# A change to a kernel

A Trainium2 kernel in raw Bass. Each change is traced through the code before it is run; then its result is given, and at the end why.

## The inputs

From the reference program:

~~~python
D_MODEL = 2048
BATCH = 1
SEQ = 256
DEPTH = 1
CHUNK = 64
N_MIXERS = 2
EPS = 1e-6
GLA_HEADS = 4
GLA_KEY_WIDTH = D_MODEL // 2
GLA_VAL_WIDTH = D_MODEL
GLA_DK = GLA_KEY_WIDTH // GLA_HEADS
GLA_DV = GLA_VAL_WIDTH // GLA_HEADS
GLA_GATE_RANK = 16
GLA_GATE_TEMP = 16.0
GLA_IN_WIDTH = 2 * GLA_KEY_WIDTH + 2 * GLA_VAL_WIDTH + GLA_GATE_RANK
S5_WIDTH = D_MODEL // 2
S5_GROUP = 16
S5_GROUPS = S5_WIDTH // S5_GROUP
S5_STATE = 64
S5_DT_MIN = 1e-3
S5_DT_MAX = 1e-1
S5_EIG_CLIP = -1e-4
MLP_HIDDEN = 4 * D_MODEL
N_HEADS = 8
HEAD_DIM = 128
ATTN_W = N_HEADS * HEAD_DIM
MOBA_BLOCK = 256
MOBA_TOPK = 3
MOBA_QCHUNK = 64
N_BUCKETS = 32
MAX_DISTANCE = 128
LRU_W = D_MODEL // 2
LRU_BLOCKS = 8
LRU_BW = LRU_W // LRU_BLOCKS
LRU_CONV = 4
LRU_C = 8.0
SC_W = D_MODEL // 2
SC_CONV = 3
D_FF = 4 * D_MODEL
N_BRANCH = 3
IN_SPLITS = (ATTN_W, ATTN_W, ATTN_W, LRU_W, LRU_W, SC_W, SC_W, SC_W, N_BRANCH * D_MODEL)
N_IN = sum(IN_SPLITS)
_drawn_inputs = setup_inputs
def setup_inputs(seed=0):
    out = dict(first_inputs(seed))
    for name, value in second_inputs(seed + 1).items():
        if name != "x":
            out[name + "_2"] = value
    return out
def setup_inputs(seed=0):
    import zlib
    import numpy as np
    out = dict(_drawn_inputs(seed))
    spreads = {}
    factors = {'gla_o_norm': 5.062,
     'mlp_norm': 2.989,
     'norm_mix_g_2': 2.793,
     'gate_b_2': 8.0,
     'rel_table_2': 6.578,
     'lru_ba_2': 64.0,
     'lru_bx_2': 28.693,
     'norm_mlp_g_2': 11.793,
     'final_g_2': 7.798,
     'lru_conv_b_2': 7.747}
    for name, (base, spread) in spreads.items():
        noise = np.random.default_rng([zlib.crc32(name.encode()), seed]).standard_normal(out[name].shape)
        drawn = base * np.exp(spread * noise) if base else spread * noise
        out[name] = __import__('jax').numpy.asarray(drawn.astype(out[name].dtype))
    for name, factor in factors.items():
        out[name] = (out[name] * factor).astype(out[name].dtype)
    return out
~~~

## The kernel

This version passes the check below. Parts that the changes do not touch are left out, as marked.

~~~python
from contextlib import ExitStack, contextmanager
import numpy as np
import concourse.bass as bass
from concourse import mybir
F32 = mybir.dt.float32
F32R = mybir.dt.float32r
ALU = mybir.AluOpType
ACT = mybir.ActivationFunctionType
AX_X = mybir.AxisListType.X
P = 128
T = 256
TT = T // P
D = 2048
KT = D // P
NB = 256
UK = 4
SLOTS = 4
PAIRS = KT // 2
EPS = 1e-6
HEADS, DK, DV, CHUNK = 4, 256, 512, 64
NCH = T // CHUNK
KEYW, VALW, RANK, TEMP = 1024, 2048, 16, 16.0
# ... lines 23 to 29 left out
BW = 3 * P
# ... lines 31 to 41 left out
PAIR0 = {"x1": 0, "gr": 8, "xm1": 16, "h1": 24, "x2": 56, "ya": 64, "yb": 64, "yc": 68, "mix": 72,
         "xm2": 80, "h2": 88}
FINAL0 = PAIR0["h2"] + 32
FUN0 = {"gr": 0, "br": 8, "gate": 12}
ROWS = {}
# ... lines 47 to 50 left out
    ROWS[_n] = (_r, _k)
    _r += _k
ROWS_A = _r
# ... lines 54 to 56 left out
    ROWS[_n] = (_r, _k)
    _r += _k
ROWS_B = _r - P
CHUNK_PAIRS = [(0, 1), (0, 2), (0, 3), (1, 2), (1, 3), (2, 3)]
class Steps:
    def __init__(self, eng, sem):
        self.eng, self.sem, self.n, self.count = eng, sem, 0, 0
    def done(self, ins):
        ins.then_inc(self.sem, 1)
        self.n, self.count = self.n + 1, self.count + 1
        self.eng.wait_ge(self.sem, self.n)
# ... lines 68 to 85 left out
def build(nc, a, out, scratch):
    ctx = ExitStack()
    top = [4352]
    def at(name, shape, dt=F32, offset=None):
        size = -(-int(np.prod(shape[1:])) * 4 // 32) * 32
        if offset is None:
            offset = top[0]
            top[0] += size
        return nc.alloc_sbuf_tensor_at(name, shape, dt, offset=offset)
    KB = 1024
    raw = at("raw", [P, SLOTS, UK, NB])
    wsp = at("wsp", [P, SLOTS, UK, 2, NB], F32R)
    xs = at("xs", [P, KT, 2, T], F32R)
    arena_h = top[0]
    hs = at("hs", [P, KT, 2, T], F32R)
    xres = at("xres", [P, KT, T])
# ... lines 102 to 106 left out
    arena_m = top[0]
    mn = at("mn", [P, LKT, T])
    xtok = at("xtok", [P, TT, D], offset=arena_z)
    vtok = at("vtok", [P, TT, VALW], offset=arena_z)
    kT = at("kT", [P, 8, T], offset=arena_z + 16 * KB)
# ... lines 112 to 132 left out
    ytok = at("ytok", [P, TT, D], offset=arena_z)
    corr = at("corr", [P, 2, 2, T])
    z = at("z", [P, 2, T])
    h = at("h", [P, 2, T])
    fo = at("fo", [P, 2, T])
    xpad = at("xpad", [P, 2, T + CONV - 1])
    sq = at("sq", [P, 2, 2, T])
    ssq = at("ssq", [P, 2, 2, T])
    rstd = at("rstd", [P, T])
# ... lines 142 to 147 stand in the diff
    ones = at("ones", [P, P])
    cst = at("cst", [P, 2])
    gmix = at("gmix", [P, KT])
    c8 = at("c8", [P, LKT])
    lam_t = at("lam_t", [P, 3, LKT])
    segm = at("segm", [P, LKT, T], offset=arena_g)
    dec = at("dec", [P, 6, LKT])
    btot = at("btot", [P, NCH, LKT])
    glow = at("glow", [RANK, T], offset=arena_g + 12 * KB)
# ... lines 157 to 166 left out
    acc = psum("acc", [P, 2, 2, 2, T])
    flat = [psum(f"misc{i}", [P, 2 * T]) for i in range(4)]
    M = [m[:].rearrange("p (a b) -> p a b", a=2) for m in flat]
    def sem(name):
        return ctx.enter_context(nc.semaphore(name))
    raw_landed = [sem(f"raw_landed{i}") for i in range(SLOTS)]
    hi_done, lo_done, unit_used = sem("hi_done"), sem("lo_done"), sem("unit_used")
    corr_ready, main_read = sem("corr_ready"), sem("main_read")
    value_ready, hi_ready, split_done = sem("value_ready"), sem("hi_ready"), sem("split_done")
    f_in, f_out = sem("f_in"), sem("f_out")
    sq_ready, ssq_done, norm_mm = sem("sq_ready"), sem("ssq_done"), sem("norm_mm")
    std_done, rstd_done, ssq_clear = sem("std_done"), sem("rstd_done"), sem("ssq_clear")
    x_landed = [sem(f"x_landed{q}") for q in range(4)]
    par_landed, wg_landed, tab_landed = sem("par_landed"), sem("wg_landed"), sem("tab_landed")
    const_done, zero_done, table_ready = sem("const_done"), sem("zero_done"), sem("table_ready")
    gain_landed, par_mm, par_done, x_mm = sem("gain_landed"), sem("par_mm"), sem("par_done"), sem("x_mm")
    bias_mm, bias_copied, bias_out, skew_landed = (sem("bias_mm"), sem("bias_copied"),
                                                   sem("bias_out"), sem("skew_landed"))
    bias_free = sem("bias_free")
    wg_hi, wg_ready, glow_mm, glow_corr, glow_done = (sem("wg_hi"), sem("wg_ready"), sem("glow_mm"),
# ... lines 187 to 193 stand in the diff
                                                  sem("o_mm"), sem("o_copied"))
    osum_done, onorm_mm, ostd_done = sem("osum_done"), sem("onorm_mm"), sem("ostd_done")
    qk_mm, attn_max, attn_exp, attn_ready = (sem("qk_mm"), sem("attn_max"), sem("attn_exp"),
                                             sem("attn_ready"))
    at_mm, at_copied, pv_mm, ya_hi, ya_done = (sem("at_mm"), sem("at_copied"), sem("pv_mm"),
                                               sem("ya_hi"), sem("ya_done"))
    qkv_ready, xc_ready, wax_landed = sem("qkv_ready"), sem("xc_ready"), sem("wax_landed")
    ga_mm, gx_mm, ga_act, gx_act = sem("ga_mm"), sem("gx_mm"), sem("ga_act"), sem("gx_act")
    lru_v, lru_s, lru_done, lam_in, lam_out = (sem("lru_v"), sem("lru_s"), sem("lru_done"),
                                               sem("lam_in"), sem("lam_out"))
    y_mm, y_copied, y_scaled, out_done = sem("y_mm"), sem("y_copied"), sem("y_scaled"), sem("out_done")
    act_steps, dve_steps, pool_steps = sem("act_steps"), sem("dve_steps"), sem("pool_steps")
    def prm(name, j=0, n=1):
        r = ROWS[name][0] + j
        return par[:, bass.ds(r, n)] if not isinstance(r, int) else par[:, r:r + n]
# ... lines 209 to 222 left out
        go(up, 0, 0, first=True)
# ... lines 224 to 263 left out
    def _(sp):
        def load(w, row, col, rnd, slot, free=False):
            src = w[bass.ds(row, UK * P), bass.ds(col, NB)].rearrange("(t p) n -> p t n", p=P)
            if not free and not (isinstance(rnd, int) and rnd == 0):
                sp.wait_ge(lo_done, SLOTS * (rnd - 1) + slot + 1)
            sp.dma_start(raw[:, slot], src).then_inc(raw_landed[slot], 16)
        def loop(lo, hi, _):
            return sp.Fori(lo, hi)
# ... lines 272 to 288 stand in the diff
        straight_walk(GLA_A + ["go"], straight)
        def up(c, i, b, rnd, g, first=False):
            block_load(w_up[0], c * D + i * NB, rnd)
        def down(c, i, b, rnd, g, last=False):
            for u in range(4):
                load(w_up[1], c * D + UK * P * u, i * NB, rnd, u)
        w_up = (a["mlp_w_up"], a["mlp_w_down"])
        mlp_walk(loop, "m1", up, down)
        sp.wait_ge(bias_out, 16)
        sp.wait_ge(o_mm, HEADS)
        for hd in range(AH):
            src = scratch[hd * P * BW + P - 1:hd * P * BW + P - 1 + P * (BW - 1)]
            sp.dma_start(skew[:, hd], src.rearrange("(p n) -> p n", n=BW - 1)[:, 0:T]).then_inc(skew_landed, 16)
        def straight2(name, i, b, rnd, g):
            w, col = w_cols[name]
            block_load(a[w], col + i * NB, rnd)
            if (name, i) == ("k", 0):
                sp.wait_ge(unit_used, SLOTS * ROUND0["q"])
                for k, g in enumerate(("lru_wa_2", "lru_wx_2")):
                    sp.dma_start(wax[:, k], a[g].rearrange("g p n -> p g n")).then_inc(wax_landed, 16)
# ... lines 309 to 322 left out
        for j in range(TT):
            for half in range(2):
                sp.wait_ge(y_scaled, 2 * j + half + 1)
                sp.dma_start(out[j * P:(j + 1) * P, half * 1024:half * 1024 + 1024],
                             ytok[:, j, half * 1024:half * 1024 + 1024]).then_inc(out_done, 16)
        sp.wait_ge(out_done, 64)
    @block.gpsimd
    def _(pool):
        own = Steps(pool, pool_steps)
        own.done(pool.memset(ident[:], 0.0))
        pool.affine_select(out=ident[:], in_=ident[:], compare_op=ALU.not_equal, fill=1.0, base=0,
                           pattern=[[-1, P]], channel_multiplier=1).then_inc(const_done, 1)
        pool.memset(ones[:], 1.0).then_inc(const_done, 1)
        pool.memset(cst[:, 0:1], EPS).then_inc(const_done, 1)
        pool.memset(cst[:, 1:2], 1.0).then_inc(const_done, 1)
        for norm in range(5):
# ... lines 339 to 354 stand in the diff
                pool.memset(xpad[:], 0.0).then_inc(zero_done, 1)
                own.done(pool.memset(segm[:], 1.0))
                first = segm[:].rearrange("p k (c s) -> p k c s", s=CHUNK)[:, :, :, 0:1]
                pool.memset(first, 0.0).then_inc(zero_done, 1)
                pool.wait_ge(zero_done, 3)
# ... lines 360 to 364 left out
    def _(pe):
        def loop(lo, hi, _):
            return pe.Fori(lo, hi)
        def gemm(b, units, g, x, ready, k0=0, tokens_out=False, mid=None, before=None, mid_unit=2):
            if not (isinstance(b, int) and b < 2):
                pe.wait_ge(main_read, b - 1)
            for u, (rnd, slot) in enumerate(units):
                if before:
                    before(u)
                pe.wait_ge(lo_done, SLOTS * rnd + slot + 1)
                for s, v in ready(u):
                    pe.wait_ge(s, v)
                for t in range(UK):
                    k = UK * u + t
                    start, stop = k == 0, (u == len(units) - 1 and t == UK - 1)
                    for j in range(2):
                        cols = slice(j * P, j * P + P)
                        if tokens_out:
                            pe.matmul(acc[:, g, j], x[:, k0 + k, 0, cols], wsp[:, slot, t], start=start,
                                      stop=False, skip_group_check=True)
                            ins = pe.matmul(acc[:, g, j, 1], x[:, k0 + k, 1, cols], wsp[:, slot, t, 0],
                                            start=False, stop=stop, skip_group_check=True)
                        else:
                            pe.matmul(acc[:, g, j], wsp[:, slot, t, 0, cols], x[:, k0 + k], start=start,
                                      stop=False, skip_group_check=True)
                            ins = pe.matmul(acc[:, g, j, 1], wsp[:, slot, t, 1, cols], x[:, k0 + k, 0],
                                            start=False, stop=stop, skip_group_check=True)
                ins.then_inc(unit_used, 1)
                if mid and u == mid_unit:
# ... lines 394 to 401 stand in the diff
                        ins = pe.matmul(M[0][:, k], ones[:], ssq[:, k, j], start=(j == 0), stop=(j == 1),
                                        skip_group_check=True)
                ins.then_inc(norm_mm, 1)
            return run
        def split_upto(base):
            return lambda u: [(split_done, base + 2 * (u + 1))]
        pe.wait_ge(const_done, 2)
# ... lines 409 to 429 stand in the diff
                if i:
                    pe.wait_ge(bias_copied, i)
                else:
                    pe.wait_ge(gate_min, 2)
                    pe.wait_ge(gate_abs, 2)
# ... lines 435 to 453 stand in the diff
                    pe.wait_ge(gate_abs, 1)
                for f in range(4):
                    ft = 4 * (i - 2) + f
                    ins = pe.matmul(M[2 + f // 2][:, f % 2], wgu[:, ft * P:(ft + 1) * P], glow[:],
                                    start=True, stop=True, skip_group_check=True)
# ... lines 459 to 477 left out
            if 2 <= step <= 5:
# ... lines 479 to 485 left out
                for dv in range(4):
# ... lines 487 to 489 left out
                    ins = pe.matmul(M[2 + dv // 2][:, dv % 2, P:T], vtok[:, 1, vals], scores_sb[:, hd % 2, 1, P:T],
                                    start=False, stop=True, skip_group_check=True)
                ins.then_inc(o_mm, 1)
            if 3 <= step <= 6:
                hd = step - 3
                pe.wait_ge(osum_done, hd + 1)
                if hd:
                    pe.wait_ge(ostd_done, hd)
                for j in range(2):
                    ins = pe.matmul(M[0][:, 0], ones[:], osq[:, j], start=(j == 0), stop=(j == 1),
# ... lines 500 to 506 stand in the diff
        straight_walk(GLA_A, straight)
        def out_proj(name, x, base):
            r0, b0 = ROUND0[name], BLOCK0[name]
            with pe.Fori(0, 4) as p:
                for g in range(2):
                    gemm(b0 + 2 * p + g, units_of(r0 + 2 * p + g, 0, 4), g, x, split_upto(base))
        out_proj("go", hs, PAIR0["gr"])
        def mlp(name, x_base, h_base, norm_no, final):
            def up(c, i, b, rnd, g, first=False):
                gemm(b, units_of(rnd, 0, 4), g, xs, split_upto(x_base),
                     mid=norm(norm_no) if first and g == 0 else None)
            def down(c, i, b, rnd, g, last=False):
                gemm(b, units_of(rnd, 0, 4), g, hs, split_upto(h_base + 8 * c))
                if last and final:
                    y_transpose(i)
            mlp_walk(loop, name, up, down)
# ... lines 523 to 529 stand in the diff
                for j in range(TT):
                    ins = pe.transpose(M[1][:, j, t * P:(t + 1) * P], h[:, t, j * P:(j + 1) * P], ident[:])
            ins.then_inc(y_mm, 1)
        mlp("m1", PAIR0["xm1"], PAIR0["h1"], 1, False)
        def hooks2(name, i):
            if (name, i) == ("k", 0):
                pe.wait_ge(rstd_done, 4)
                for j in range(TT):
                    ins = pe.transpose(M[2][:, j, 0:P], rstd[:, j * P:(j + 1) * P], ident[:])
                ins.then_inc(rcol_mm, 1)
# ... lines 540 to 543 left out
            if s < AH:
# ... lines 545 to 548 left out
                pe.matmul(flat[1][:, P:BW], q2[:, s, P:T], k2[:, s, :], start=True, stop=True,
                          skip_group_check=True).then_inc(qk_mm, 1)
# ... lines 551 to 557 left out
            if 2 <= s <= AH + 1:
# ... lines 559 to 562 left out
                pe.matmul(M[3][:, 0], v2[:, 0, hd * AD:(hd + 1) * AD], attnT[:, 0:T], start=True, stop=False,
                          skip_group_check=True)
                pe.matmul(M[3][:, 0, P:T], v2[:, 1, hd * AD:(hd + 1) * AD], attnT[:, T:BW], start=False,
                          stop=True, skip_group_check=True).then_inc(pv_mm, 1)
            if 4 <= s < 12:
# ... lines 568 to 572 left out
                elif li:
                    pe.wait_ge(gx_act, li)
                for j in range(2):
                    ins = pe.matmul(M[0][:, j], wax[:, kind, 2 * li + j], xc[:, 2 * li + j], start=True, stop=True,
                                    skip_group_check=True)
                ins.then_inc(gx_mm if kind else ga_mm, 1)
        def straight2(name, i, b, rnd, g):
            mid = norm(2, two=True) if (name, i) == ("q", 0) else None
# ... lines 581 to 583 left out
        def mix(j, n, b, rnd, first, units, g):
            if j % 2 == 0:
                gemm(b, units_of(rnd, first, units), g, xs, lambda u: [])
            else:
                x, k0 = ((hs, 0), (hs, LKT), (ycs, 0))[j // 2]
                gemm(b, units_of(rnd, first, units), g, x,
                     lambda u: [(split_done, PAIR0["mix"])] + ([(ya_done, AH)] if j == 1 else []), k0=k0)
        mix_walk(loop, mix)
# ... lines 592 to 598 stand in the diff
                                stop=(k == 1), skip_group_check=True)
        ins.then_inc(norm_mm, 1)
    def look_ahead(rnd, first, n):
        return units_of(rnd + 1, first, n)
    def is_past_end(rnd):
        return isinstance(rnd, int) and rnd >= ROUNDS
    @block.scalar
    def _(act):
        own = Steps(act, act_steps)
# ... lines 608 to 610 left out
        def split_hi(rnd, slot):
            if is_past_end(rnd):
                return
            act.wait_ge(raw_landed[slot], 16 * (rnd + 1))
            if not (isinstance(rnd, int) and rnd == 0):
                act.wait_ge(unit_used, SLOTS * (rnd - 1) + slot + 1)
            act.activation(wsp[:, slot, :, 0], raw[:, slot], ACT.Copy).then_inc(hi_done, 1)
        def evac(b, rnd, first, n, g):
            ahead = look_ahead(rnd, first, n)
            for r, s in ahead[:-1]:
                split_hi(r, s)
            r, s = units_of(rnd, first, n)[-1]
            act.wait_ge(unit_used, SLOTS * r + s + 1)
# ... lines 624 to 634 stand in the diff
                    ins = act.activation(sq[:, 1, j], kt_of(xres, 2 * i + j), ACT.Square, scale=prm(gain, 2 * i + j))
            ins.then_inc(sq_ready, 1)
        def function(no, func, biases=None):
            act.wait_ge(f_in, no + 1)
            if biases is None:
                act.activation(fo[:], z[:], func).then_inc(f_out, 1)
            else:
                for j in range(2):
                    ins = act.activation(fo[:, j], z[:, j], func, bias=biases[j])
                ins.then_inc(f_out, 1)
        def std(n):
            act.wait_ge(norm_mm, n + 1)
            act.activation(rtmp[:], M[0][:, 0], ACT.Sqrt, scale=1.0 / D, bias=cst[:, 0:1]).then_inc(std_done, 1)
            if n == 2:
# ... lines 649 to 660 stand in the diff
                act.activation(bias_rows[:, i], flat[3][:, 0:BW], ACT.Copy).then_inc(bias_copied, 1)
            if (name, i) == ("gq", 0):
                act.wait_ge(bias_copied, AH)
                act.dma_start(scratch.rearrange("(h p n) -> p h n", h=AH, p=P), bias_rows[:]).then_inc(bias_out, 16)
            if (name, i) == ("gk", 0):
                act.wait_ge(wg_landed, 32)
                act.wait_ge(zero_done, 1)
                act.activation(wgs[:, :, 0, 0:RANK], wg_raw[:], ACT.Copy).then_inc(wg_hi, 1)
            if (name, i) == ("gk", 1):
                act.wait_ge(glow_mm, 1)
                act.activation(fo[0:RANK, 0], M[1][0:RANK, 1], ACT.Copy).then_inc(glow_corr, 1)
# ... lines 672 to 680 left out
            if (name, i) == ("gv", 4):
                own.done(act.activation(lam_t[:, 0], prm("lru_lambda_2", 0, LKT), ACT.Abs))
                act.activation(lam_t[:, 1], lam_t[:, 0], ACT.Exp, scale=-1.0).then_inc(lam_in, 1)
            if (name, i) == ("gv", 0):
                act.wait_ge(gate_abs, 2)
                own.done(act.activation(lat[:], lat[:], ACT.Exp, scale=-1.0))
                act.activation(lat[:], lat[:], ACT.Ln, bias=cst[:, 1:2]).then_inc(gate_ln, 1)
            if (name, i) == ("gv", 3):
                act.wait_ge(suffix_done, 1)
                act.activation(lat[:], lat[:], ACT.Exp, scale=1.0 / TEMP).then_inc(suffix_exp, 1)
                act.wait_ge(dec_diff, 1)
                act.activation(dec[:], dec[:], ACT.Exp, scale=1.0 / TEMP).then_inc(dec_done, 1)
# ... lines 693 to 702 left out
            if 3 <= step <= 6:
                hd = step - 3
                act.wait_ge(onorm_mm, hd + 1)
                act.activation(rtmp[:], M[0][:, 0], ACT.Sqrt, scale=1.0 / DV, bias=cst[:, 0:1]).then_inc(ostd_done, 1)
            if 2 <= step <= 5:
                hd = step - 2
                act.wait_ge(o_mm, hd + 1)
                if hd:
                    act.wait_ge(onorm_mm, hd)
                for k in range(2):
                    act.activation(osb[:, 4 * hd + 2 * k:4 * hd + 2 * k + 2], M[2 + k], ACT.Copy)
# ... lines 714 to 722 stand in the diff
                    act.wait_ge(bias_out, 16)
                emit(PAIR0["gr"] + i, hs, i)
            gla_hooks(name, i)
        straight_walk(GLA_A, gla)
        def out_proj(name, pairs0, norm_no):
            with own.loop(0, 4, 0) as p:
                for g in range(2):
                    i = 2 * p + g
                    evac(BLOCK0[name] + i, ROUND0[name] + i, 0, 4, g)
# ... lines 732 to 749 left out
        def l2_hooks(name, i):
# ... lines 751 to 754 left out
            def weights():
                act.wait_ge(attn_max, s + 1)
                act.activation(attn[:, 0:P], attn[:, 0:P], ACT.Exp, bias=amax[:, 0:1], accum_out=asum[:, 0:1])
                act.activation(attn[:, P:BW], attn[:, P:BW], ACT.Exp, bias=amax[:, 1:2],
                               accum_out=asum[:, 1:2]).then_inc(attn_exp, 1)
            if 1 <= s <= AH:
# ... lines 761 to 763 left out
                act.activation(attnT[:], flat[2][:, 0:BW], ACT.Copy).then_inc(at_copied, 1)
            if 2 <= s <= AH + 1:
                act.wait_ge(pv_mm, s - 1)
                act.activation(hs[:, s - 2, 0], M[3][:, 0], ACT.Copy).then_inc(ya_hi, 1)
# ... lines 768 to 777 left out
            if 6 <= s <= 12 and s % 2 == 0:
                li = (s - 6) // 2
                act.wait_ge(lru_s, li + 1)
                act.activation(lru_u[:], lru_t[:], ACT.Sqrt, scale=-0.25).then_inc(lru_v, 1)
            if 4 <= s < 12 and s % 2:
# ... lines 783 to 789 left out
                ins.then_inc(gx_act, 1)
# ... lines 791 to 796 left out
                act.activation(gate_a[:], lru_a[:], ACT.Square).then_inc(lru_v, 1)
# ... lines 798 to 810 left out
        def mix(j, n, b, rnd, first, units, g):
            evac(b, rnd, first, units, g)
            if j % 2 == 0:
                function(FUN0["gate"] + 3 * n + j // 2, ACT.Sigmoid,
                         [prm("gate_b_2", (j // 2) * KT + 2 * n + k) for k in range(2)])
            if j == 5:
                emit(PAIR0["mix"] + n, mixs, n)
        mix_walk(loop, mix)
        out_proj("lo", PAIR0["xm2"], 3)
        def y_copy(i):
            if isinstance(i, int) and i == 0:
                return
# ... lines 823 to 829 stand in the diff
        y_copy(PAIRS)
        act.wait_ge(norm_mm, 5)
        act.activation(rcol[:], M[0][:, 0, 0:4:2], ACT.Sqrt, scale=1.0 / D, bias=cst[:, 0:1]).then_inc(std_done, 1)
    @block.vector
    def _(dve):
        own = Steps(dve, dve_steps)
        UP, DOWN, LASTD, MIX = 2, 2, 2, 8
        PER = {"up": UP, "down": DOWN, "chunk": 4 * UP + 4 * DOWN, "last": LASTD, "mix": MIX}
        def loop(lo, hi, kind):
            return own.loop(lo, hi, PER[kind])
        def split_lo(rnd, slot):
            if is_past_end(rnd):
                return
# ... lines 843 to 851 stand in the diff
        def last_split(rnd, first, n):
            split_lo(*look_ahead(rnd, first, n)[-1])
        def emit(pair_no, dst, i, src=h):
            dve.wait_ge(hi_ready, pair_no + 1)
            dve.tensor_tensor(pair(dst, i)[:, :, 1], src[:], pair(dst, i)[:, :, 0].bitcast(F32),
                              ALU.subtract).then_inc(split_done, 1)
            dve.wait_ge(split_done, pair_no + 1)
        def gained(i, gain):
            for j in range(2):
                g = gmix[:, bass.ds(2 * i + j, 1)] if gain == "gmix" else prm(gain, 2 * i + j)
                ins = dve.tensor_scalar(h[:, j], kt_of(xres, 2 * i + j), g, None, ALU.mult)
            ins.then_inc(value_ready, 1)
        def scaled(dst, factor=1.0):
            return dve.scalar_tensor_tensor(out=dst, in0=z[:], scalar=factor, in1=bc(rstd), op0=ALU.mult, op1=ALU.mult)
# ... lines 866 to 882 stand in the diff
            dve.tensor_copy(par[:, P:P + ROWS_B], M[3][:, 1, 0:ROWS_B]).then_inc(par_done, 1)
            dve.wait_ge(par_done, 2)
            dve.tensor_scalar(prm("lru_bx_2", 0, LKT), prm("lru_bx_2", 0, LKT), 0.5, None, ALU.mult)
            dve.tensor_tensor(gmix[:], prm("final_norm", 0, KT), prm("norm_mix_g_2", 0, KT), ALU.mult)
            own.done(dve.tensor_scalar(lam_t[:, 2], prm("lru_lambda_2", 0, LKT), -1.0, 0.0, ALU.mult, ALU.max))
        def softplus():
# ... lines 889 to 894 left out
            own.done(dve.tensor_scalar(e, s2, 1.0 / 15, 1.0 / 13, ALU.mult, ALU.add))
            for k in (11, 9, 7, 5, 3, 1):
                own.done(dve.tensor_tensor(e, e, s2, ALU.mult))
                own.done(dve.tensor_scalar(e, e, 1.0 / k, None, ALU.add))
            own.done(dve.tensor_tensor(e, e, s1, ALU.mult))
            own.done(dve.scalar_tensor_tensor(out=e, in0=e, scalar=2.0, in1=lam_t[:, 2], op0=ALU.mult, op1=ALU.add))
            dve.tensor_scalar(c8[:], e, -8.0, None, ALU.mult).then_inc(lam_out, 1)
        def gla_hooks(name, i):
# ... lines 903 to 909 stand in the diff
            if (name, i) == ("gk", 1):
# ... lines 911 to 918 stand in the diff
                    ins = dve.tensor_copy(tbc[:, hd], table[:, hd:hd + 1].to_broadcast([NBUCKET + 1, P]))
                ins.then_inc(table_ready, 1)
            if name == "gk" and i in (2, 3):
                dve.wait_ge(gate_abs, i - 1)
                for f in range(4):
                    ft = 4 * (i - 2) + f
                    ins = dve.tensor_scalar(mn[:, ft], M[2 + f // 2][:, f % 2], prm("gla_b_gate", ft), 0.0, ALU.add, ALU.min)
# ... lines 926 to 933 left out
            if (name, i) == ("gv", 3):
                by = [t[:].rearrange("p k (c s) -> p (k c) s", s=CHUNK) for t in (lat, mn)]
                n = LKT * NCH
                dve.tensor_tensor(by[0], by[1][:, :, CHUNK - 1:CHUNK].to_broadcast([P, n, CHUNK]), by[1],
                                  ALU.subtract).then_inc(suffix_done, 1)
# ... lines 939 to 958 left out
            if 3 <= step <= 6:
                hd = step - 3
                dve.wait_ge(ostd_done, hd + 1)
                own.done(dve.reciprocal(rres[:], rtmp[:]))
                own.done(dve.tensor_tensor(osb[:, 4 * hd:4 * hd + 4], osb[:, 4 * hd:4 * hd + 4], bc(rres, 4), ALU.mult))
            if 2 <= step <= 5:
                dve.wait_ge(o_copied, step - 1)
                dve.tensor_tensor(osq[:, 0:2], osq[:, 0:2], osq[:, 2:4], ALU.add).then_inc(osum_done, 1)
        def inv_rms(std_no):
            dve.wait_ge(std_done, std_no)
# ... lines 969 to 977 stand in the diff
                own.done(scaled(qT[:, 2 * i:2 * i + 2], DK ** -0.5))
            if name == "gv":
                for j in range(TT):
                    ins = dve.tensor_scalar(vtok[:, j, i * NB:(i + 1) * NB], z[:, j], rcol[:, j:j + 1], None, ALU.mult)
                own.done(ins)
            if name == "gr":
                scaled(z[:]).then_inc(f_in, 1)
# ... lines 985 to 991 left out
                dve.tensor_tensor(h[:], h[:], fo[:], ALU.mult).then_inc(value_ready, 1)
# ... lines 993 to 1009 left out
        def mlp(name, h_base, std_no, gain, pairs0):
            def up(c, i, b, rnd, g, first=False):
# ... lines 1012 to 1015 left out
                dve.scalar_tensor_tensor(out=z[:], in0=h[:], scalar=0.0, in1=h[:], op0=ALU.max,
                                         op1=ALU.mult).then_inc(value_ready, 1)
# ... lines 1018 to 1031 left out
        def l2_hooks(name, i):
# ... lines 1033 to 1054 left out
            if 2 <= s <= AH + 1:
                dve.wait_ge(ya_hi, s - 1)
                dve.tensor_tensor(hs[:, s - 2, 1], M[3][:, 0], hs[:, s - 2, 0].bitcast(F32),
                                  ALU.subtract).then_inc(ya_done, 1)
# ... lines 1059 to 1078 left out
        def conv(dst, j, width, weight, shift, bias=None):
            for k in range(width):
                src = xpad[:, j, shift + k:shift + k + T]
# ... lines 1082 to 1093 left out
        def second(name, i, b, rnd, g):
            take(b, rnd, 0, 4, g)
            if (name, i) == ("q", 0):
                dve.wait_ge(std_done, 3)
                own.done(dve.reciprocal(rres[:], rtmp[:]))
                own.done(dve.tensor_tensor(rstd[:], rres[:], rres[:], ALU.mult))
                dve.tensor_tensor(rstd[:], rstd[:], M[0][:, 1], ALU.mult).then_inc(rstd_done, 1)
                dve.wait_ge(std_done, 4)
                own.done(dve.reciprocal(rstd[:], rtmp[:]))
                dve.tensor_tensor(rstd[:], rstd[:], rres[:], ALU.mult).then_inc(rstd_done, 1)
                dve.wait_ge(rstd_done, 4)
            if name in ("q", "k"):
                scaled(pair(q2 if name == "q" else k2, i)).then_inc(qkv_ready, 1)
# ... lines 1107 to 1113 stand in the diff
                ins.then_inc(qkv_ready, 1)
                dve.wait_ge(qkv_ready, 9 + i)
            if name == "xr":
                if i == 0:
                    dve.wait_ge(zero_done, 2)
                own.done(scaled(xpad[:, :, CONV - 1:]))
# ... lines 1120 to 1133 left out
            if name == "br":
                scaled(z[:]).then_inc(f_in, 1)
                dve.wait_ge(f_out, FUN0["br"] + i + 1)
                dve.tensor_tensor(h[:], fo[:], pair(xc, i), ALU.mult).then_inc(value_ready, 1)
            if name == "scb":
                own.done(scaled(z[:]))
                dve.tensor_tensor(h[:], z[:], pair(cc, i), ALU.mult).then_inc(value_ready, 1)
# ... lines 1141 to 1147 left out
        def mix(j, n, b, rnd, first, units, g):
# ... lines 1149 to 1152 left out
            if j % 2 == 0:
                scaled(z[:]).then_inc(f_in, 1)
            elif branch == 0:
                own.done(dve.tensor_tensor(h[:], z[:], fo[:], ALU.mult))
            else:
                own.done(dve.tensor_tensor(z[:], z[:], fo[:], ALU.mult))
                ins = dve.tensor_tensor(h[:], h[:], z[:], ALU.add)
                if branch == 2:
                    ins.then_inc(value_ready, 1)
# ... lines 1162 to 1169 left out
        dve.wait_ge(std_done, 6)
        own.done(dve.reciprocal(rcol[:], rcol[:]))
        dve.wait_ge(y_copied, PAIRS)
        for j in range(TT):
            for half in range(2):
                part = ytok[:, j, half * 1024:half * 1024 + 1024]
                dve.tensor_scalar(part, part, rcol[:, j:j + 1], None, ALU.mult).then_inc(y_scaled, 1)
# ... lines 1177 to 1181 left out
def kernel(**inputs):
# ... lines 1183 to 1200 left out
    scratch = nc.dram_tensor("bias_scratch", (AH * P * BW,), F32, kind="Internal").ap()
# ... lines 1202 to 1205 left out
~~~

## The check

Each version is built for the chip and then run in the instruction-level simulator with its race detector on. The run must end, and the outputs must be finite and agree with the reference within bounds. A version can fail by a data race, a semaphore race, a deadlock, NaN or inf, wrong values, a read of memory that it has not written, or a refusal by the build. The simulator fills memory that was never written with NaN and refuses most reads of bytes that still belong to an earlier tile.

## Change 1, to the kernel above

~~~diff
--- before.py
+++ after.py
@@ -142,6 +142,8 @@
     rres = at("rres", [P, T])
     rtmp = at("rtmp", [P, T])
     rcol = at("rcol", [P, TT])
+    xsum = at("xsum", [P, TT])
+    xsquare = at("xsquare", [P, D], offset=arena_m)
     par = at("par", [P, 2 * P])
     stage = at("stage", [P, 2, P], offset=arena_g + 13 * KB)
     ident = at("ident", [P, P])
@@ -187,7 +189,8 @@
                                                       sem("glow_corr"), sem("glow_done"))
     gate_mm, gate_abs, gate_min, gate_ln = (sem("gate_mm"), sem("gate_abs"), sem("gate_min"),
                                             sem("gate_ln"))
-    rcol_mm, rcol_done = sem("rcol_mm"), sem("rcol_done")
+    rcol_mm = sem("rcol_mm")
+    x_kept_even, x_kept_odd, diag_ready = sem("x_kept_even"), sem("x_kept_odd"), sem("diag_ready")
     suffix_done, suffix_exp, dec_diff, dec_done = (sem("suffix_done"), sem("suffix_exp"),
                                                    sem("dec_diff"), sem("dec_done"))
     kd_ready, sc_mm, sc_copied, o_mm, o_copied = (sem("kd_ready"), sem("sc_mm"), sem("sc_copied"),
@@ -272,17 +275,23 @@
         def block_load(w, col, rnd):
             for u in range(4):
                 load(w, UK * P * u, col, rnd, u)
+        def parameters(names):
+            for name in names:
+                r, k = ROWS[name]
+                sp.dma_start(stage[r % P:r % P + k, r // P], a[name].rearrange("(r p) -> r p", p=P)).then_inc(par_landed, 16)
         for q in range(4):
             cols = slice(q * UK * P, (q + 1) * UK * P)
             sp.dma_start(xtok[:, :, cols], a["x"][:, cols].rearrange("(j p) n -> p j n", p=P)).then_inc(x_landed[q], 16)
-        block_load(a["gla_w_in"], KEYW, 0)
+            load(a["gla_w_in"], UK * P * q, KEYW, 0, q)
         sp.dma_start(wg_raw[:], a["gla_w_in"][:, 2 * KEYW + 2 * VALW:].rearrange("(t p) n -> p t n", p=P)
                      ).then_inc(wg_landed, 16)
+        others = list(ROWS)[1:]
+        for u in range(4):
+            load(a["gla_w_in"], UK * P * u, KEYW + NB, 1, u)
+            parameters(others[4 * u:4 * u + 4])
         sp.dma_start(wgu[:], a["gla_w_gate_up"]).then_inc(wg_landed, 16)
-        for name, (r, k) in list(ROWS.items())[1:]:
-            sp.dma_start(stage[r % P:r % P + k, r // P], a[name].rearrange("(r p) -> r p", p=P)).then_inc(par_landed, 16)
         def straight(name, i, b, rnd, g):
-            if (name, i) == ("gk", 0):
+            if name == "gk" and i < 2:
                 return
             w, col = w_cols[name]
             block_load(a[w], col + i * NB, rnd)
@@ -339,16 +348,16 @@
             two = norm == 2
             if norm:
                 pool.wait_ge(norm_mm, norm)
-            own.done(pool.memset(ssq[:], 0.0))
-            with pool.Fori(0, PAIRS) as i:
-                pool.wait_ge(sq_ready, 8 * norm + i + 1)
-                if norm:
-                    pool.wait_ge(ssq_done, 8 * norm + i)
-                else:
-                    pool.wait_ge(ssq_done, i)
-                for k in range(1 + two):
-                    ins = pool.tensor_tensor(ssq[:, k], ssq[:, k], sq[:, k], ALU.add)
-                ins.then_inc(ssq_done, 1)
+                own.done(pool.memset(ssq[:], 0.0))
+                with pool.Fori(0, PAIRS) as i:
+                    pool.wait_ge(sq_ready, 8 * (norm - 1) + i + 1)
+                    if norm > 1:
+                        pool.wait_ge(ssq_done, 8 * (norm - 1) + i)
+                    else:
+                        pool.wait_ge(ssq_done, i)
+                    for k in range(1 + two):
+                        ins = pool.tensor_tensor(ssq[:, k], ssq[:, k], sq[:, k], ALU.add)
+                    ins.then_inc(ssq_done, 1)
             if norm == 0:
                 pool.memset(wgs[:].bitcast(F32), 0.0).then_inc(zero_done, 1)
                 own.done(pool.memset(table[:], NEG))
@@ -394,8 +403,8 @@
                     mid()
         def norm(n, two=False):
             def run():
-                pe.wait_ge(ssq_done, 8 * (n + 1))
-                for s, v in {0: [], 1: [(ostd_done, HEADS)], 2: [(std_done, 2)], 3: [(gx_act, 4)]}[n]:
+                pe.wait_ge(ssq_done, 8 * n)
+                for s, v in {1: [(ostd_done, HEADS)], 2: [(std_done, 2)], 3: [(gx_act, 4)]}[n]:
                     pe.wait_ge(s, v)
                 for k in range(1 + two):
                     for j in range(2):
@@ -409,21 +418,31 @@
         pe.wait_ge(gain_landed, 16)
         pe.transpose(M[3][:, 0, 0:KT], stage[0:KT, 0], ident[0:KT, 0:KT]).then_inc(par_mm, 1)
         def inputs(u):
-            for i in ((0, 1, 2, 3, 4), (5, 6), (7,), ())[u]:
+            for i in ((0, 1, 2, 3, 4, 5), (6, 7), (), ())[u]:
                 if i % 2 == 0:
                     pe.wait_ge(x_landed[i // 2], 16)
-                if i >= 3:
-                    pe.wait_ge(value_ready, i - 2)
+                if i == 3:
+                    pe.wait_ge(par_done, 1)
+                if i >= 4:
+                    pe.wait_ge(split_done, i - 3)
+                    pe.wait_ge((x_kept_even, x_kept_odd)[i % 2], i // 2 - 1)
                 for t in range(2):
                     for j in range(TT):
                         k = 2 * i + t
-                        ins = pe.transpose(M[i % 3][:, t, j * P:(j + 1) * P], xtok[:, j, k * P:(k + 1) * P], ident[:])
+                        ins = pe.transpose(M[i % 4][:, t, j * P:(j + 1) * P], xtok[:, j, k * P:(k + 1) * P], ident[:])
                 ins.then_inc(x_mm, 1)
-            if u == 3:
-                pe.wait_ge(par_landed, 16 * (len(ROWS) - 1))
-                pe.wait_ge(par_done, 1)
-                pe.transpose(M[3][:, 0, 0:ROWS_A], stage[0:ROWS_A, 0], ident[0:ROWS_A, 0:ROWS_A])
-                pe.transpose(M[3][:, 1, 0:ROWS_B], stage[0:ROWS_B, 1], ident[0:ROWS_B, 0:ROWS_B]).then_inc(par_mm, 1)
+        def first_norm():
+            pe.wait_ge(diag_ready, 1)
+            pe.wait_ge(x_kept_even, 4)
+            pe.wait_ge(const_done, 2)
+            for j in range(TT):
+                ins = pe.matmul(M[0][:, 0, j * P:(j + 1) * P], ones[:], h[:, 0, j * P:(j + 1) * P], start=True, stop=True,
+                                skip_group_check=True)
+            ins.then_inc(norm_mm, 1)
+            pe.wait_ge(par_landed, 16 * (len(ROWS) - 1))
+            pe.wait_ge(x_kept_odd, 4)
+            pe.transpose(M[3][:, 0, 0:ROWS_A], stage[0:ROWS_A, 0], ident[0:ROWS_A, 0:ROWS_A])
+            pe.transpose(M[3][:, 1, 0:ROWS_B], stage[0:ROWS_B, 1], ident[0:ROWS_B, 0:ROWS_B]).then_inc(par_mm, 1)
         def hooks(name, i):
             if name == "gv":
                 pe.wait_ge(table_ready, 1)
@@ -435,19 +454,13 @@
                 pe.matmul(flat[3][:, 0:BW], tbc[:, i], onehot[:], start=True, stop=True).then_inc(bias_mm, 1)
             if (name, i) == ("gk", 1):
                 pe.wait_ge(wg_ready, 1)
-                pe.wait_ge(std_done, 1)
                 for k in range(KT):
                     pe.matmul(M[1], wgs[:, k, 0], xs[:, k], start=(k == 0), stop=False, skip_group_check=True)
                     ins = pe.matmul(M[1][:, 1], wgs[:, k, 1], xs[:, k, 0], start=False, stop=(k == KT - 1),
                                     skip_group_check=True)
                 ins.then_inc(glow_mm, 1)
-                pe.wait_ge(rstd_done, 1)
-                for j in range(TT):
-                    ins = pe.transpose(M[2][:, j, 0:P], rstd[:, j * P:(j + 1) * P], ident[:])
-                ins.then_inc(rcol_mm, 1)
             if name == "gk" and i in (2, 3):
                 pe.wait_ge(glow_done, 1)
-                pe.wait_ge(rcol_done, 1)
                 pe.wait_ge(par_done, 2)
                 if i == 3:
                     pe.wait_ge(gate_min, 1)
@@ -500,7 +513,8 @@
                                     skip_group_check=True)
                 ins.then_inc(onorm_mm, 1)
         def straight(name, i, b, rnd, g):
-            mid, before = (norm(0), inputs) if (name, i) == ("gk", 0) else (None, None)
+            mid = first_norm if (name, i) == ("gk", 1) else None
+            before = inputs if (name, i) == ("gk", 0) else None
             gemm(b, units_of(rnd, 0, 4), g, xs, split_upto(PAIR0["x1"]), tokens_out=(name == "gv"), mid=mid,
                  before=before, mid_unit=3)
             hooks(name, i)
@@ -523,7 +537,7 @@
         def y_transpose(i):
             if isinstance(i, int) and i == 0:
                 return
-            pe.wait_ge(value_ready, FINAL0 + i)
+            pe.wait_ge(value_ready, FINAL0 - PAIRS + i)
             if not (isinstance(i, int) and i == 1):
                 pe.wait_ge(y_copied, i - 1)
             for t in range(2):
@@ -592,7 +606,7 @@
         out_proj("lo", mixs, PAIR0["mix"])
         mlp("m2", PAIR0["xm2"], PAIR0["h2"], 3, True)
         y_transpose(PAIRS)
-        pe.wait_ge(ssq_done, 40)
+        pe.wait_ge(ssq_done, 32)
         for j in range(TT):
             for k in range(2):
                 ins = pe.matmul(M[0][:, 0, 2 * j:2 * j + 2], ssq[:, 0, k, j * P:(j + 1) * P], ones[:, 0:2], start=(k == 0),
@@ -624,11 +638,11 @@
             act.activation(corr[:, g], acc[:, g, :, 1], ACT.Copy).then_inc(corr_ready, 1)
             split_hi(*ahead[-1])
         def emit(pair_no, dst, i, src=h):
-            act.wait_ge(value_ready, pair_no + 1)
+            act.wait_ge(value_ready, pair_no + 1 - PAIRS)
             act.activation(pair(dst, i)[:, :, 0], src[:], ACT.Copy).then_inc(hi_ready, 1)
         def squares(n, i, gain=None):
-            if not (n == 0 and isinstance(i, int) and i == 0):
-                act.wait_ge(ssq_done, 8 * n + i)
+            if not (n == 1 and isinstance(i, int) and i == 0):
+                act.wait_ge(ssq_done, 8 * (n - 1) + i)
             ins = act.activation(sq[:, 0], pair(xres, i), ACT.Square)
             if gain:
                 for j in range(2):
@@ -649,12 +663,30 @@
                 act.wait_ge(rstd_done, 3)
                 act.activation(rtmp[:], rstd[:], ACT.Sqrt, scale=1.0 / D, bias=cst[:, 0:1]).then_inc(std_done, 1)
         act.dma_start(stage[0:KT, 0], a["gla_norm"].rearrange("(r p) -> r p", p=P)).then_inc(gain_landed, 16)
+        act.wait_ge(par_done, 1)
         for i in range(PAIRS):
-            emit(PAIR0["x1"] + i, xs, i, src=(h, fo)[i % 2])
-            squares(0, i)
+            act.wait_ge(x_mm, i + 1)
+            for j in range(2):
+                ins = act.activation(xs[:, 2 * i + j, 0], M[i % 4][:, j], ACT.Copy, scale=prm("gla_norm", 2 * i + j))
+            ins.then_inc(hi_ready, 1)
             if i % 2 == 1:
+                act.activation(xres[:, 2 * i:2 * i + 2], M[i % 4], ACT.Copy).then_inc(x_kept_odd, 1)
                 split_hi(0, i // 2)
         act.wait_ge(const_done, 4)
+        def first_evac(g):
+            def token_squares(j):
+                for q in range(4):
+                    act.wait_ge(x_landed[q], 16)
+                own.done(act.activation(xsquare[:], xtok[:, j], ACT.Square, accum_out=xsum[:, j:j + 1]))
+            split_hi(1, 0)
+            split_hi(1, 1)
+            token_squares(0)
+            split_hi(1, 2)
+            token_squares(1)
+            split_hi(1, 3)
+            act.activation(rcol[:], xsum[:], ACT.Sqrt, scale=1.0 / D, bias=cst[:, 0:1]).then_inc(std_done, 1)
+            act.wait_ge(unit_used, SLOTS)
+            act.activation(corr[:, g], acc[:, g, :, 1], ACT.Copy).then_inc(corr_ready, 1)
         def gla_hooks(name, i):
             if name == "gv":
                 act.wait_ge(bias_mm, i + 1)
@@ -714,9 +746,10 @@
                     ins = act.activation(osq[:, 2 * k:2 * k + 2], M[2 + k], ACT.Square)
                 ins.then_inc(o_copied, 1)
         def gla(name, i, b, rnd, g):
-            evac(b, rnd, 0, 4, g)
             if (name, i) == ("gk", 0):
-                std(0)
+                first_evac(g)
+            else:
+                evac(b, rnd, 0, 4, g)
             if name == "gr":
                 function(FUN0["gr"] + i, ACT.Sigmoid)
                 if i == 0:
@@ -823,7 +856,7 @@
             act.wait_ge(y_mm, i)
             act.activation(ytok[:, :, bass.ds(NB * (i - 1), NB)], M[1], ACT.Copy).then_inc(y_copied, 1)
         def to_output(i):
-            act.wait_ge(value_ready, FINAL0 + i + 1)
+            act.wait_ge(value_ready, FINAL0 + i + 1 - PAIRS)
             squares(4, i)
             y_copy(i)
         mlp("m2", PAIR0["h2"], 3, to_output)
@@ -843,9 +876,11 @@
             dve.wait_ge(hi_done, SLOTS * rnd + slot + 1)
             dve.tensor_tensor(wsp[:, slot, :, 1], raw[:, slot], wsp[:, slot, :, 0].bitcast(F32),
                               ALU.subtract).then_inc(lo_done, 1)
-        def take(b, rnd, first, n, g):
+        def take(b, rnd, first, n, g, then=None):
             for r, s in look_ahead(rnd, first, n)[:-1]:
                 split_lo(r, s)
+            if then:
+                then()
             dve.wait_ge(corr_ready, b + 1)
             dve.tensor_tensor(z[:], acc[:, g, :, 0], corr[:, g], ALU.add).then_inc(main_read, 1)
             dve.wait_ge(main_read, b + 1)
@@ -866,17 +901,35 @@
         dve.wait_ge(par_mm, 1)
         dve.tensor_copy(par[:, 0:KT], M[3][:, 0, 0:KT]).then_inc(par_done, 1)
         dve.wait_ge(par_done, 1)
-        for i in range(PAIRS + 1):
-            if i < PAIRS:
-                dve.wait_ge(x_mm, i + 1)
-                dve.tensor_copy(xres[:, 2 * i:2 * i + 2], M[i % 3])
-                for j in range(2):
-                    ins = dve.tensor_scalar((h, fo)[i % 2][:, j], M[i % 3][:, j], prm("gla_norm", 2 * i + j), None, ALU.mult)
-                ins.then_inc(value_ready, 1)
-            if i:
-                emit(PAIR0["x1"] + i - 1, xs, i - 1, src=(h, fo)[(i - 1) % 2])
-            if i and i % 2 == 0:
-                split_lo(0, i // 2 - 1)
+        for i in range(PAIRS):
+            dve.wait_ge(x_mm, i + 1)
+            if i % 2 == 0:
+                dve.tensor_copy(xres[:, 2 * i:2 * i + 2], M[i % 4]).then_inc(x_kept_even, 1)
+            dve.wait_ge(hi_ready, i + 1)
+            for j in range(2):
+                ins = dve.scalar_tensor_tensor(out=xs[:, 2 * i + j, 1], in0=M[i % 4][:, j], scalar=prm("gla_norm", 2 * i + j),
+                                               in1=xs[:, 2 * i + j, 0].bitcast(F32), op0=ALU.mult, op1=ALU.subtract)
+            ins.then_inc(split_done, 1)
+            if i % 2 == 1:
+                split_lo(0, i // 2)
+        def first_take(g):
+            for u in range(4):
+                split_lo(1, u)
+            dve.wait_ge(std_done, 1)
+            own.done(dve.reciprocal(rcol[:], rcol[:]))
+            dve.wait_ge(const_done, 1)
+            for j in range(TT):
+                ins = dve.tensor_scalar(h[:, 0, j * P:(j + 1) * P], ident[:], rcol[:, j:j + 1], None, ALU.mult)
+            ins.then_inc(diag_ready, 1)
+            dve.wait_ge(corr_ready, 1)
+            dve.tensor_tensor(z[:], acc[:, g, :, 0], corr[:, g], ALU.add).then_inc(main_read, 1)
+            dve.wait_ge(main_read, 1)
+        def first_keys():
+            dve.wait_ge(norm_mm, 1)
+            dve.tensor_copy(rstd[:], M[0][:, 0]).then_inc(rstd_done, 1)
+            dve.wait_ge(rstd_done, 1)
+            own.done(scaled(kT[:, 0:2]))
+            parameters()
         def parameters():
             dve.wait_ge(par_mm, 2)
             dve.tensor_copy(par[:, KT:ROWS_A], M[3][:, 0, KT:ROWS_A])
@@ -903,7 +956,6 @@
             if (name, i) == ("gv", 5):
                 softplus()
             if (name, i) == ("gk", 0):
-                parameters()
                 dve.wait_ge(wg_hi, 1)
                 dve.tensor_tensor(wgs[:, :, 1, 0:RANK], wg_raw[:], wgs[:, :, 0, 0:RANK].bitcast(F32),
                                   ALU.subtract).then_inc(wg_ready, 1)
@@ -911,8 +963,6 @@
                 dve.wait_ge(glow_corr, 1)
                 own.done(dve.tensor_tensor(glow[:], M[1][0:RANK, 0], fo[0:RANK, 0], ALU.add))
                 dve.tensor_tensor(glow[:], glow[:], rstd[0:RANK], ALU.mult).then_inc(glow_done, 1)
-                dve.wait_ge(rcol_mm, 1)
-                dve.tensor_copy(rcol[:], M[2][:, :, 0]).then_inc(rcol_done, 1)
                 dve.wait_ge(tab_landed, 32)
                 dve.wait_ge(glow_mm, 1)
                 for hd in range(AH):
@@ -969,9 +1019,11 @@
             dve.reciprocal(rstd[:], rtmp[:]).then_inc(rstd_done, 1)
             dve.wait_ge(rstd_done, std_no)
         def gla(name, i, b, rnd, g):
-            take(b, rnd, 0, 4, g)
             if (name, i) == ("gk", 0):
-                inv_rms(1)
+                first_take(g)
+                gla_hooks(name, i)
+                return
+            take(b, rnd, 0, 4, g, first_keys if (name, i) == ("gk", 1) else None)
             if name == "gk":
                 own.done(scaled(kT[:, 2 * i:2 * i + 2]))
             if name == "gq":
@@ -1107,7 +1159,7 @@
                 dve.wait_ge(qkv_ready, i + 1 + (4 if name == "k" else 0))
             if name == "v":
                 if i == 0:
-                    dve.wait_ge(rcol_mm, 2)
+                    dve.wait_ge(rcol_mm, 1)
                     own.done(dve.tensor_copy(rcol[:], M[2][:, :, 0]))
                 for j in range(TT):
                     ins = dve.tensor_scalar(v2[:, j, i * NB:(i + 1) * NB], z[:, j], rcol[:, j:j + 1], None, ALU.mult)
~~~

### Trace

**Step 1. The hunks.**
1. Adds `xsum` and `xsquare` [P, D] at `arena_m`, over `mn`.
2. Drops `rcol_done`; adds `x_kept_even`, `x_kept_odd`, `diag_ready`.
3. SP: round 0 loads interleave with x, round 1 loads with the parameters; `wgu` moves down, behind them.
4. Pool: norm 0 no longer sums; `ssq_done` and `sq_ready` counts fall by 8.
5. PE `norm`: same shift.
6. PE `inputs`: four banks `M[i % 4]`, new waits; `first_norm` writes `M[0]` and `M[3]`.
7. PE ("gk", 1): drops `wait_ge(std_done, 1)` and the `rstd` transpose; ("gk", 2) and ("gk", 3) drop the `rcol_done` wait.
8. `first_norm` becomes `mid` of block 1.
9. to 11. `value_ready` and `ssq_done` targets shift by 8.
12. ACT reads `M[i % 4]` into `xs` hi and odd `xres`; `first_evac`.
13. ACT: `first_evac` replaces `evac` and `std(0)`; `to_output` shifts.
14. DVE: `take(then=)`; new input loop, `first_take`, `first_keys`.
15. DVE: `parameters()` moves; the `rcol` copy goes; `rcol_mm` target 2 becomes 1.

**Step 2. Counts.** The eight input increments of `value_ready` are gone, and `emit` waits `pair_no + 1 - PAIRS`: for `PAIR0["gr"]` = 8 that is 1. `hi_ready` and `split_done` still get eight input increments. Norms 1 to 4 give `ssq_done` = 32. `norm_mm` 1 comes from `first_norm`, `std_done` 1 from `first_evac`, `rstd_done` 1 from `first_keys`. `rcol_mm` has one increment left. The printed counts agree.

**Step 3. Two readers of one input bank.** Each `M[k]` is [P, 512] fp32, one full bank. Can ACT and DVE read it together?

Trip i = 0, ACT:
`act.wait_ge(x_mm, i + 1)`, then two activations read `M[0][:, j]`, then `hi_ready` = 1.

Trip i = 0, DVE:
`dve.wait_ge(x_mm, i + 1)`, then `dve.tensor_copy(xres[:, 2 * i:2 * i + 2], M[i % 4])`.

The line `dve.wait_ge(hi_ready, i + 1)` stands after that copy. Both engines are released by `par_done` 1 and `x_mm` 1, and both read `M[0]` on all 128 partitions with nothing between them. Trips 2, 4 and 6 repeat this on `M[2]`, `M[0]`, `M[2]`.

Odd trip i = 1: ACT increments `hi_ready` to 2 and then issues `act.activation(xres[...], M[i % 4], ACT.Copy)`. DVE passes `hi_ready` 2 and reads `M[1][:, j]` in `scalar_tensor_tensor`. No wait on `x_kept_odd` stands on DVE, so the two reads of `M[1]` overlap. Trips 3, 5 and 7 do the same on `M[3]`, `M[1]`, `M[3]`.

The Trainium skill, "PSUM — Partial Sum Buffer", states that two engines on one bank and quadrant at once raise a collision, a ScalarE read against a VectorE read included, and that the readers get wrong data. In the old loop only DVE read these banks. This is an unordered bank conflict, met on the first input trip.

**Step 4. Reuse of the input banks by PE.** Trip 3 writes `M[3]` after `par_done` 1, the DVE copy of the gains. Trip 4 writes `M[0]` after `split_done` 1 and `x_kept_even` 1; `split_done` 1 follows `hi_ready` 1, which covers ACT. Trip 5 waits `split_done` 2 and `x_kept_odd` 1. Trip 7 waits 4 and 2. These writes are ordered.

**Step 5. Deadlock in round 0?** Unit 0 needs `lo_done` 1 and `split_done` 2, which need only `x_mm` 2. Trip 5 needs DVE trip 1 and ACT trip 1, both free of PE's gemm. SP's round 1 load of slot u waits `lo_done` u + 1, given by `split_lo(0, u)`. `split_hi(1, 3)` waits `unit_used` 4, which block 0 gives without `mid`. `first_norm` waits `diag_ready`, which follows `std_done` 1, and `first_keys` waits `norm_mm` 1 after `split_lo(2, 0..2)`, which need `unit_used` 5 to 7, all given before `mid`. No cycle forms.

**Step 6. `first_norm` on `M[0]` and `M[3]`.** The last readers of `M[0]` are trip 4's; `x_kept_even` 4 and block 0's `split_done` 8 cover them. `M[3]` is covered by `x_kept_odd` 4 and `split_done` 8. Each matmul has `start=True, stop=True` on its own columns; the second clears bits, not data. `ones` times `diag(rcol[:, j])` puts token j·128 + n's inverse rms in column n on every partition, which is the layout of `rstd`. `h[:, 0]` is written whole before `diag_ready`.

**Step 7. The removed `std_done` wait at ("gk", 1).** The hook writes `M[1]`, last read by ACT at trip 5 (`x_kept_odd` 3) and DVE (`split_done` 6). PE has waited for 4 and 8 by then, so the bank is free.

**Step 8. `xsum` into the Sqrt.** `token_squares` uses `own.done`, so ACT waits for completion before reading `xsum` or rewriting `xsquare`. `cst` is covered by `const_done` 4. `xsquare` is 8192 bytes per partition; `LKT` is 8 by `ft` up to 7, so `mn` is also 8192 bytes. `mn` is first written at ("gk", 2), after DVE's `std_done` 1 wait. Both operands are legal for ACT.

**Step 9. `kT` against `xtok`.** `xtok` is 2 × 2048 × 4 = 16384 bytes at `arena_z`, and `kT` starts at `arena_z + 16 * KB`, so they do not overlap. `vtok` overwrites `xtok` only after DVE has passed `std_done` 1.

**Step 10. `z` between blocks 0 and 1.** `first_keys` scales `z` into `kT[:, 0:2]` under `own.done`, before `take` rewrites `z`. ACT's gate step reads `par` at ("gk", 2); those lines are left out.

**Step 11. Same-engine neighbours.** DVE trip 0's copy and the following op write different tensors. ACT's write of `xs` hi reaches PE through `hi_ready` and `split_done`. ACT's odd `xres` writes are ordered for PE by `x_kept_odd` 4, and later DVE work waits on PE increments after that.

**Step 12. Rounding of the split.** ACT stores hi of `scale * in`, and DVE computes `in * gain - hi` from the same bank, so hi + lo restores the product.

**Step 13. Weighing.** Counts, bank reuse by PE, liveness and values close on the quoted lines. One finding stays open: the ACT and DVE reads of `M[0]` at trip 0, and of the input bank on every later trip, are unordered. The missing order holds on every schedule and comes before any other new access of note. How the detector treats two reads of one bank is not printed, which leaves room for a pass. On the hardware rule cited in step 3, the forecast is a PSUM bank conflict reported as a data race at the first input trip.

Verdict before the run: it fails with a data race (chance of passing: 42 in 100).

### Result

The version failed with a data race.

~~~text
PsumBankConflict: PSUM bank conflict (core 0): Activation READ(misc0) and the earlier DVE READ(misc0) both use PSUM bank 4, partitions 0-31, and nothing orders them: the earlier instruction is DVE instruction #2 and engine Activation is only synchronized with DVE instructions through #1.
Prior Instruction I-14321 : DVE TensorCopy wait:S[x_mm]>=1 out=[dt.float32@xres_53_set:[[4096, 128], [1, 512]]] in=[dt.float32@misc0_set:[[512, 128], [1, 512]]]  update:S[x_kept_even]++1
Current Instruction I-11167 : ACT Activation wait:S[x_mm]>=1 out=[dt.float32r@xs_51_set:[[8192, 128], [1, 256]]] in=[dt.float32@misc0_set:[[512, 128], [1, 256]], 0, dt.float32@par_95_set:[[256, 128], [1, 1]], 0] func=ActivationFunctionType.Copy 
~~~

## Trying a fix

Step 3 found it: the DVE copy after x_mm 1 is instruction #2, while ACT knows only #1, the par_done copy; both read misc0, bank 4. Even copies must follow hi_ready; odd ACT copies, the same slip, must precede it.

~~~diff
--- before.py
+++ after.py
@@ -667,9 +667,10 @@
         for i in range(PAIRS):
             act.wait_ge(x_mm, i + 1)
+            if i % 2 == 1:
+                act.activation(xres[:, 2 * i:2 * i + 2], M[i % 4], ACT.Copy).then_inc(x_kept_odd, 1)
             for j in range(2):
                 ins = act.activation(xs[:, 2 * i + j, 0], M[i % 4][:, j], ACT.Copy, scale=prm("gla_norm", 2 * i + j))
             ins.then_inc(hi_ready, 1)
             if i % 2 == 1:
-                act.activation(xres[:, 2 * i:2 * i + 2], M[i % 4], ACT.Copy).then_inc(x_kept_odd, 1)
                 split_hi(0, i // 2)
         act.wait_ge(const_done, 4)
@@ -904,7 +905,7 @@
         for i in range(PAIRS):
             dve.wait_ge(x_mm, i + 1)
+            dve.wait_ge(hi_ready, i + 1)
             if i % 2 == 0:
                 dve.tensor_copy(xres[:, 2 * i:2 * i + 2], M[i % 4]).then_inc(x_kept_even, 1)
-            dve.wait_ge(hi_ready, i + 1)
             for j in range(2):
                 ins = dve.scalar_tensor_tensor(out=xs[:, 2 * i + j, 1], in0=M[i % 4][:, j], scalar=prm("gla_norm", 2 * i + j),
~~~

On every trip all ACT reads of the bank now end before hi_ready rises, and all DVE reads follow it. PE's reuse still waits for split_done and the kept counts, so ACT's next read of that bank comes after DVE's last. No count changes and no cycle forms, since ACT needs only x_mm and, in split_hi, a landed load. The remaining risk is a fault later in the kernel that this early stop hid, in lines left out. Chance of passing: 82 in 100.

The patched version passed the check.

The pass confirms that ordering the bank's readers clears the report, and the check found no fault behind it; the patched version was not run on a chip. Both moves cure real overlaps. They give up only the overlap of ACT's and DVE's reads of one bank, on even and odd trips. No run tested the odd-trip hunk alone, so its need rests on the recount. The forecast's risk in left-out lines did not appear.

## Why change 1 failed

The rule comes from the Trainium skill, "PSUM — Partial Sum Buffer": two engines may not use one bank and quadrant at once, even when both only read. A wait that both engines make on the writer's increment does not order them against each other.

Before the change only DVE read these banks in the input loop, so no second engine's read could meet its own there.

A chip would be harmed if the reads overlap: that page reports a collision error and wrong data for a ScalarE read against a VectorE read (not run on a chip here).

The trace in hindsight. Step 3 decided it, and the result settles step 13's doubt: the detector flags two unordered reads of one bank. The run stopped before step 3's second finding, ACT's `xres` copy after `hi_ready` on odd trips; the patched version orders that pair too.

Steps 4 and 7 hold: `split_done` and the kept counts order PE's reuse, and the counts 3 and 6 for `M[1]` recount correctly. Step 8 inferred `LKT` = 8, and step 10 rested on left-out lines.

To carry over. When a change gives a PSUM bank a second engine, reading or writing, check on every trip that any two accesses by different engines to one quadrant of that bank are ordered, for example by placing the later after a wait on an increment that the earlier carries, or that a later compute instruction or a drain of its engine carries. A shared wait on the producer's semaphore does not order the two readers.
